# A change to a kernel

A Trainium2 kernel in raw Bass. Each change is traced through the code before it is run; then its result is given, and at the end why.

## The inputs

From the reference program:

~~~python
D_MODEL = 1024
BATCH = 1
SEQ = 2048
DEPTH = 2
DEC_BATCH = 8
DEC_SEQ = 8
PAST_LEN = 16384
PAGE_SIZE = 128
N_PAIRS = DEPTH // 2
GLA_HEADS = 4
GLA_DK = D_MODEL // 16
GLA_DV = D_MODEL // 8
GLA_RANK = 16
GLA_TAU = 16.0
RET_HEADS = 4
RET_DK = D_MODEL // 16
RET_DV = D_MODEL // 8
AB_CHUNK = 64
ROPE_BASE = 10000.0
GDN_HEADS = 8
GDN_DK = D_MODEL // 8
GDN_DV = D_MODEL // 8
CONV_W = 4
CONV_CH = GDN_HEADS * (2 * GDN_DK + GDN_DV)
GDN_CHUNK = 64
EPS = 1e-6
kernel_name = "hybrid_gla_retnet_gdn_adaln_step"
F32 = jnp.float32
_drawn_inputs = setup_inputs
def setup_inputs(seed: int = 0) -> dict:
    key = jax.random.key(seed)
    ks = jax.random.split(key, 24)
    nrm = jax.random.normal
    n_ab = 2 * GLA_HEADS * GLA_DK + 2 * GLA_HEADS * GLA_DV + GLA_RANK + 2 * RET_HEADS * RET_DK + 2 * RET_HEADS * RET_DV
    w_ab = GLA_HEADS * GLA_DV + RET_HEADS * RET_DV
    n_c = CONV_CH + GDN_HEADS * GDN_DV + 2 * GDN_HEADS
    w_c = GDN_HEADS * GDN_DV
    dt = jnp.exp(jax.random.uniform(ks[20], (N_PAIRS, GDN_HEADS), minval=np.log(1e-3), maxval=np.log(1e-1)))
    return {
        "x_prompt": nrm(ks[0], (BATCH, SEQ, D_MODEL), F32),
        "x_sample": nrm(ks[1], (DEC_BATCH, DEC_SEQ, D_MODEL), F32),
        "state_gla": 0.1 * nrm(ks[2], (N_PAIRS, DEC_BATCH, GLA_HEADS, GLA_DK, GLA_DV), F32),
        "state_ret": 0.1 * nrm(ks[3], (N_PAIRS, DEC_BATCH, RET_HEADS, RET_DK, RET_DV), F32),
        "state_delta": 0.1 * nrm(ks[4], (N_PAIRS, DEC_BATCH, GDN_HEADS, GDN_DK, GDN_DV), F32),
        "state_conv": nrm(ks[5], (N_PAIRS, DEC_BATCH, CONV_W - 1, CONV_CH), F32),
        "c_prompt": nrm(ks[6], (BATCH, D_MODEL), F32),
        "c_sample": nrm(ks[7], (DEC_BATCH, D_MODEL), F32),
        "w_ada": nrm(ks[8], (DEPTH, D_MODEL, 3 * D_MODEL), F32) * D_MODEL ** -0.5,
        "b_ada": 0.02 * nrm(ks[9], (DEPTH, 3 * D_MODEL), F32),
        "g_pre": 1.0 + 0.02 * nrm(ks[10], (DEPTH, D_MODEL), F32),
        "g_post": 1.0 + 0.02 * nrm(ks[11], (DEPTH, D_MODEL), F32),
        "w_in_ab": nrm(ks[12], (N_PAIRS, D_MODEL, n_ab), F32) * D_MODEL ** -0.5,
        "w_gla_gate_up": nrm(ks[13], (N_PAIRS, GLA_RANK, GLA_HEADS * GLA_DK), F32) * GLA_RANK ** -0.5,
        "b_gla_gate": 0.1 * nrm(ks[14], (N_PAIRS, GLA_HEADS * GLA_DK), F32),
        "g_norm_gla": 1.0 + 0.02 * nrm(ks[15], (N_PAIRS, GLA_DV), F32),
        "g_norm_ret": 1.0 + 0.02 * nrm(ks[16], (N_PAIRS, RET_DV), F32),
        "w_out_ab": nrm(ks[17], (N_PAIRS, w_ab, D_MODEL), F32) * w_ab ** -0.5,
        "w_in_c": nrm(ks[18], (N_PAIRS, D_MODEL, n_c), F32) * D_MODEL ** -0.5,
        "conv_c": nrm(ks[19], (N_PAIRS, CONV_W, CONV_CH), F32) * CONV_W ** -0.5,
        "a_log_c": jnp.log(jax.random.uniform(ks[21], (N_PAIRS, GDN_HEADS), minval=1.0, maxval=16.0)),
        "dt_bias_c": dt + jnp.log(-jnp.expm1(-dt)),
        "g_norm_c": 1.0 + 0.02 * nrm(ks[22], (N_PAIRS, GDN_DV), F32),
        "w_out_c": nrm(ks[23], (N_PAIRS, w_c, D_MODEL), F32) * w_c ** -0.5,
    }
def setup_inputs(seed=0):
    import zlib
    import numpy as np
    out = dict(_drawn_inputs(seed))
    spreads = {}
    factors = {'g_post': 3.959, 'g_norm_gla': 5.89, 'g_norm_ret': 5.768, 'g_norm_c': 7.105}
    for name, (base, spread) in spreads.items():
        noise = np.random.default_rng([zlib.crc32(name.encode()), seed]).standard_normal(out[name].shape)
        drawn = base * np.exp(spread * noise) if base else spread * noise
        out[name] = __import__('jax').numpy.asarray(drawn.astype(out[name].dtype))
    for name, factor in factors.items():
        out[name] = (out[name] * factor).astype(out[name].dtype)
    return out
~~~

## The kernel

This version passes the check below. Parts that the changes do not touch are left out, as marked.

~~~python
from contextlib import ExitStack
import numpy as np
import concourse.bass as bass
from concourse import mybir
F32 = mybir.dt.float32
BF16, F16 = mybir.dt.bfloat16, mybir.dt.float16
ALU = mybir.AluOpType
ACT = mybir.ActivationFunctionType
P = 128
D = 1024
KT = D // P
BLK = 512
# ... lines 13 to 25 left out
HB = 64
C9 = 1 + NSEQ
LEVELS = (2, 4, 8, 16, 32)
# ... lines 29 to 81 left out
def bc(ap, shape):
    return ap.to_broadcast(shape)
# ... lines 84 to 101 left out
class Steps:
# ... lines 103 to 106 left out
    def link(self, ins, tick=None):
# ... lines 108 to 110 left out
        if tick:
            self.eng.sem_inc(tick, 1)
# ... lines 113 to 117 left out
def wait_apart(eng, sem, value, tick):
    wait(eng, sem, value)
    eng.sem_inc(tick, 1)
# ... lines 121 to 146 left out
class Cond:
# ... lines 148 to 150 left out
        self.w, self.mod, self.gpre, self.gpost, self.gp, self.gs, self.cT = w, mod, gpre, gpost, gp, gs, cT
# ... lines 152 to 156 left out
        self.small_in, self.mm, self.chain, self.mod_ready = s("c_small_in"), s("c_mm"), s("c_chain"), s("c_mod_ready")
# ... lines 158 to 163 left out
    def load(self, eng, n):
        if n >= self.ring:
            eng.wait_ge(self.mm, n - self.ring + 1)
        src = self.io["w_ada"][self.layer].rearrange("(k p) n -> p k n", p=P)[:, :, n * 512:(n + 1) * 512]
        eng.dma_start(self.w[n % self.ring], src).then_inc(self.w_in[n % self.ring], 16)
    def load_halves(self, eng, j):
        if 2 * j >= self.ring:
            eng.wait_ge(self.mm, 2 * j - self.ring + 2)
# ... lines 172 to 183 left out
    def pair(self, pe, j, ks=range(KT)):
# ... lines 185 to 187 left out
        before = [i for i in range(j) if self.psM[i] is self.psM[j]]
# ... lines 189 to 196 left out
        if KT - 1 in ks:
            last.then_inc(self.mm, 2)
    def add(self, dve, n):
        part = self.part(n)
        dve.wait_ge(self.mm, n + 1)
# ... lines 202 to 236 left out
    def gates(self, act, js=range(4)):
        for j in js:
            act.wait_ge(self.spread, j + 1)
            dst, rows = (self.gp, P) if j < 2 else (self.gs, NS)
            act.activation(dst[:, (j % 2) * 512:(j % 2 + 1) * 512], self.psG[j][0:rows, :], ACT.Copy).then_inc(self.gate_ready, 1)
    def store(self, sp):
# ... lines 243 to 245 left out
        sp.dma_start(self.io["gate_s"][self.layer], self.gs).then_inc(self.out, 16)
class Prep:
    def __init__(self, nc, ph, layer, x_prompt, x_sample, modT, ident, nt, pst, keep, room=None):
        self.nc, self.layer, self.xp, self.xs, self.modT, self.ident, self.nt = nc, layer, x_prompt, x_sample, modT, ident, nt
# ... lines 250 to 266 left out
        self.half_set, self.tick = s("half_set"), s("tick")
# ... lines 268 to 272 left out
    def square(self, act, t, par, half, n, junk=None):
# ... lines 274 to 294 left out
    def rstd(self, pool, t, par, n):
        wait_apart(pool, self.sq, t + 1, self.tick)
# ... lines 297 to 310 left out
    def raw_low(self, act, t):
        act.wait_ge(self.tr, t + 1)
        dst = self.room[:, 0:4, t * P:(t + 1) * P]
        act.activation(dst, self.pst[0][:].rearrange("p (k n) -> p k n", n=P), ACT.Copy).then_inc(self.hf_a, 1)
# ... lines 315 to 318 left out
    def first_low(self, act, modT_ready, m_a, m_v, hi):
# ... lines 320 to 326 left out
        def upper(k):
            act.wait_ge(m_v if k % 2 else m_a, k // 2 + 1)
            act.activation(h[0][:, k, :], raw[:, k, :], ACT.Copy).then_inc(hi, 1)
# ... lines 330 to 394 left out
    def split_hi(self, act, t, low, col, n, room):
# ... lines 396 to 398 left out
        act.activation(room[0][:, :, col:col + n], self.hf[:, :, 0:n], ACT.Copy).then_inc(self.hi_done, 1)
# ... lines 400 to 403 left out
class Weights:
# ... lines 405 to 417 left out
    def hi(self, act, u, load=True):
        if load:
            self.load(act, u + self.slots - 1)
        if u < len(self.units):
            c0, m = self.units[u]
            act.wait_ge(self.stage_in[u % self.slots], 16 * (u // self.slots + 1))
            act.activation(self.place(0, c0, m), self.stage[u % self.slots][:, :, 0:m], ACT.Copy).then_inc(self.hi_done, 1)
# ... lines 425 to 430 left out
class RowWeights:
# ... lines 432 to 443 left out
    def hi(self, act, u):
# ... lines 445 to 447 left out
        act.activation(self.w[0][:, self.at(u), :], self.stage[u % 2], ACT.Copy).then_inc(self.hi_done, 1)
# ... lines 449 to 456 left out
def product(nc, dst, lhs, rhs, before=lambda k: None):
# ... lines 458 to 462 left out
def phase_in_ab(nc, io, modT, seq):
# ... lines 464 to 466 left out
    tab0 = io["raw"].enter_context(nc.sbuf_tensor("tab0", [P, width(first_names)], F32))
    io["keep32"] = io["keep"].enter_context(nc.sbuf_tensor("keep32", [P, 8 * D], F32))
    ph = Phase(nc, "inab")
    nb, nt = seq // BLK, seq // P
    names = ["reset", "reset_s", "dec", "dec_s", "retd", "retd_s"]
    tab = ph.sb("tab", [P, width(names)])
    tv = {**table_views(tab0, first_names), **table_views(tab, names)}
# ... lines 474 to 492 left out
    bank = ph.banks([f"b{i}" for i in range(RING)])
# ... lines 494 to 510 left out
    mm, evac = ph.sem("mm"), ph.sem("evac")
# ... lines 512 to 536 left out
    TURN = (4, 10, 18, 24)
    SQUARE, LOW, HI = (1, 7, 15, 20), (5, 15, 19, 25), (8, 17, 22, 28)
# ... lines 539 to 549 left out
    def _(sp):
# ... lines 551 to 628 left out
        sp.wait_ge(mm, G * nb)
# ... lines 630 to 641 left out
    def _(pool):
# ... lines 643 to 647 left out
        pool.wait_ge(cond.mm, 4)
# ... lines 649 to 670 left out
    def _(act):
# ... lines 672 to 674 left out
        act.activation(cT[:], bank[3][:, 0:KT * C9].rearrange("p (k c) -> p k c", c=C9), ACT.Copy).then_inc(cT_ready, 1)
# ... lines 676 to 697 left out
        def groups(b, n, next_square, first=False, rows_at={}):
            chain.turn(2 * b)
            for q, g in enumerate(order(n)):
                src = bank[q % RING]
                act.wait_ge(mm, b * G + q + 1)
                if g == 0:
                    wait(act, centred, b)
                    wait(act, decays, b)
                    act.activation(glr[:, 0:n], src[:, 0:n], ACT.Copy).then_inc(evac, 1)
                elif g < 5:
                    if g == 1:
                        act.wait_ge(u_free, b + 1)
                    act.activation(u[:, g - 1, 0:n], src[:, 0:n], ACT.Copy).then_inc(evac, 1)
                elif g < 7:
                    act.activation(y[:, g - 5, 0:n], src[:, 0:n], ACT.Identity, bias=bgu[:, g - 5:g - 4]).then_inc(evac, 1)
                elif g < 11:
                    if g == 7:
                        act.wait_ge(r_free, b + 1)
                    act.activation(r[:, g - 7, 0:n], src[:, 0:n], ACT.Copy).then_inc(evac, 1)
                else:
                    j = g - 15
                    act.wait_ge(vz_out[j % 4], 16 * (b * TPB + j // 4 + 1))
                    act.activation(vz[:, j % 4, :], src[:], ACT.Copy if j < (2 * TPB if n == BLK else 1) else ACT.Silu).then_inc(evac, 1)
# ... lines 721 to 762 left out
    def _(dve):
# ... lines 764 to 783 left out
        def work(b, n, next_tiles):
# ... lines 785 to 802 left out
            if n == BLK:
                l8 = l[:].rearrange("p g (t n) -> p (g t) n", n=P)
                y8 = y[:].rearrange("p g (t n) -> p (g t) n", n=P)
                dve.tensor_tensor(y8, l8, bc(l8[:, :, P // 2 - 1:P // 2], [P, 2 * TPB, P]), ALU.subtract).then_inc(centred, 1)
# ... lines 807 to 834 left out
            else:
                dve.tensor_tensor(r[:, :, 0:n], r[:, :, 0:n], tv["dec_s"].rearrange("p (g n) -> p g n", n=NS), ALU.mult).then_inc(r_done, 1)
# ... lines 837 to 845 left out
    def _(pe):
# ... lines 847 to 868 left out
        def groups(b, n, next_tiles, first=False):
# ... lines 870 to 872 left out
            for q, g in enumerate(order(n)):
# ... lines 874 to 906 left out
                last.then_inc(mm, 1)
# ... lines 908 to 917 left out
class Finish:
# ... lines 919 to 936 left out
        self.half_set, self.tick = s("half_set"), s("tick")
# ... lines 938 to 944 left out
    def project(self, pe, t, n, half, heads=range(H)):
# ... lines 946 to 958 left out
    def rstd(self, pool, t, n):
        pool.wait_ge(self.sq, 2 * t + 2)
        pool.tensor_tensor(self.ms[0:n, 0:1], self.ss[0:n, 0:1], self.ss[0:n, 1:2], ALU.add).then_inc(self.ms1, 1)
        wait_apart(pool, self.ms1, t + 1, self.tick)
# ... lines 963 to 1019 left out
class Early:
# ... lines 1021 to 1027 left out
        self.x_in, self.sq, self.msd, self.rsd, self.xnd, self.tr, self.done, self.tick = (
            s(f"e_{n}") for n in ("x_in", "square", "mean", "rstd", "normed", "turned", "raw", "tick"))
# ... lines 1030 to 1037 left out
    def rstd(self, pool, t):
        wait_apart(pool, self.sq, t + 1, self.tick)
# ... lines 1040 to 1042 left out
    def norm(self, act, t):
        act.wait_ge(self.rsd, t + 1)
        act.activation(self.xn, self.x, ACT.Copy, scale=self.rs[:, t:t + 1]).then_inc(self.xnd, 1)
# ... lines 1046 to 1056 left out
    def scale_low(self, act):
# ... lines 1058 to 1064 left out
        for k in range(KT):
# ... lines 1066 to 1068 left out
            act.activation(self.h[0][:, k, :], self.tmp[k % 4], ACT.Copy).then_inc(self.hi, 1)
# ... lines 1070 to 1089 left out
def phase_mix_ab(nc, io, seq):
    stage_next = io["stage_next"] = io["keep"].enter_context(nc.sbuf_tensor("stage_next", [P, KT, 512], F32))
    ph = Phase(nc, "mixab")
    nt = seq // P
    names = ["incl", "incl_s", "seq", "eye_h"]
    tab = ph.sb("tab", [P, width(names)])
    tv = {**io["first_tables"], **table_views(tab, names)}
# ... lines 1097 to 1106 left out
    S = ph.sb("S", [P, PAIRS, DV])
# ... lines 1108 to 1122 left out
    turned, ktok_ready, scored, masked, s1_ready, o_done = s("k_turned"), s("ktok_ready"), s("scored"), s("masked"), s("s1_ready"), s("o_done")
# ... lines 1124 to 1128 left out
    fin = Finish(nc, ph, (y0, y1), None, None, io["x1"], io["x1_s"], io["rows_out"])
# ... lines 1130 to 1166 left out
    def _(sp):
# ... lines 1168 to 1205 left out
        sp.wait_ge(cond.mm, 4)
# ... lines 1207 to 1222 left out
    def _(pool):
# ... lines 1224 to 1229 left out
        def rstd(t, n):
            wait_apart(pool, var_ready, t + 1, fin.tick)
# ... lines 1232 to 1250 left out
    def _(act):
        def ktok_copy(t, n):
            act.wait_ge(turned, t + 1)
            wait(act, kv_done, t)
            act.activation(ktok[0:n], kv0[0:n, :].rearrange("p (g c) -> p g c", g=PAIRS), ACT.Copy).then_inc(ktok_ready, 1)
# ... lines 1256 to 1305 left out
    def _(dve):
# ... lines 1307 to 1319 left out
        def decay_in(t, par, half):
# ... lines 1321 to 1323 left out
            dve.tensor_tensor(S1[:], S[:], bc(dec[par][:, 0:4].unsqueeze(2), [P, PAIRS, DV]), ALU.mult).then_inc(s1_ready, 1)
# ... lines 1325 to 1346 left out
        def update(t, par):
            dve.wait_ge(kv_done, t + 1)
            chain.link(dve.tensor_tensor(U[:], S1[:], kv1[:].rearrange("p (g d) -> p g d", g=PAIRS), ALU.add))
            dve.tensor_tensor(S[:], U[:], bc(dec[par][:, 4:8].unsqueeze(2), [P, PAIRS, DV]), ALU.mult).then_inc(state_ready, 1)
# ... lines 1351 to 1382 left out
        def by_sequence(p):
            dve.tensor_tensor(vm[p % 2][:], bc(v[0][0:NS, 2 * p:2 * p + 2, :].rearrange("n h d -> n (h d)").unsqueeze(1), [NS, NSEQ, 2 * DV]),
                              bc(tv["seq"][0:NS, :].unsqueeze(2), [NS, NSEQ, 2 * DV]), ALU.mult).then_inc(vm_ready, 1)
# ... lines 1386 to 1407 left out
        for p in range(PAIRS):
# ... lines 1409 to 1413 left out
            dve.tensor_tensor(Ss[p][:], Ss[p][:], bc(dec_s[:, p, :].unsqueeze(2), [P, NSEQ, DV]), ALU.mult).then_inc(state_ready, 1)
# ... lines 1415 to 1421 left out
        dve.tensor_copy(eye2.rearrange("p (e c) -> p e c", e=2), bc(tv["eye_h"].unsqueeze(1), [P, 2, HB])).then_inc(eye_ready, 1)
# ... lines 1423 to 1426 left out
    def _(pe):
        ident = tv["ident"]
        def turn_k(t, par, half, n):
            pe.wait_ge(tile_in[par], 64 * (half + 1))
            wait(pe, ktok_ready, t)
            for p in range(PAIRS):
                last = nc.tensor.transpose(kv0[0:n, p * P:(p + 1) * P], qk[par][:, 4 + p, 0:n], ident)
            last.then_inc(turned, 1)
        def scores(t, par):
            wait_apart(pe, oT_ready, t - 1, fin.tick)
# ... lines 1437 to 1456 left out
        def key_values(t, par):
            pe.wait_ge(ktok_ready, t + 1)
# ... lines 1459 to 1496 left out
        q, half = qk[0], nt // 2
# ... lines 1498 to 1522 left out
        pe.wait_ge(ktok_ready, nt + 1)
# ... lines 1524 to 1550 left out
def phase_in_c(nc, io, modT, seq):
    ph = Phase(nc, "inc")
    nb, nt = seq // BLK, seq // P
    names = ["incl", "incl_s", "sel_ab"]
    tab = ph.sb("tab", [P, width(names)])
    tv = {**io["first_tables"], **table_views(tab, names)}
    UNITS = [(i * P, min(P, N_C - i * P)) for i in range((N_C + P - 1) // P)]
    stages, rows = in_c_stages(io["stage_next"])
# ... lines 1559 to 1573 left out
    bank = ph.banks([f"b{i}" for i in range(RING)])
# ... lines 1575 to 1579 left out
    zero, mm, evac, conv_done, silu_done = s("zero"), s("mm"), s("evac"), s("conv_done"), s("silu_done")
# ... lines 1581 to 1596 left out
    TURN, SQUARE, LOW, HI = (5, 11, 17, 23), (1, 7, 13, 19), (6, 12, 18, 24), (9, 15, 21, 27)
# ... lines 1598 to 1617 left out
    def _(sp):
# ... lines 1619 to 1623 left out
        sp.dma_start(alog[:, 0, :], io["a_log_c"].unsqueeze(0).to_broadcast([P, H])).then_inc(small_in, 16)
        sp.dma_start(alog[:, 1, :], io["dt_bias_c"].unsqueeze(0).to_broadcast([P, H])).then_inc(small_in, 16)
# ... lines 1626 to 1651 left out
        sp.wait_ge(mm, G * (nb - 1))
# ... lines 1653 to 1707 left out
    def _(act):
# ... lines 1709 to 1718 left out
        def groups(b, next_square, first=False, final=False):
# ... lines 1720 to 1723 left out
            for g, label in enumerate(ORDER):
                src = bank[(b * G + g) % RING]
                act.wait_ge(mm, b * G + g + 1)
                if g < NCH:
                    act.wait_ge(conv_done, NCH * b + g + 1)
                    act.activation(ub[g % 2][:, CONV - 1:], src[:], ACT.Copy).then_inc(evac, 1)
                else:
# ... lines 1731 to 1734 left out
                    elif j == 2 * TPB:
                        act.wait_ge(z_out[0], 16 * (TPB * b + TPB + 1))
                        act.activation(zb[0][:], src[:], ACT.Copy).then_inc(evac, 1)
# ... lines 1738 to 1740 left out
                if final and g in TAIL:
                    k = TAIL.index(g)
                    act.wait_ge(tail_turned, k + 1)
                    for e in range(2):
                        act.activation(tails[2 * k + e][0:CONV - 1, :], ext[e][0:CONV - 1, :], ACT.Copy).then_inc(tail_ready, 1)
# ... lines 1746 to 1766 left out
        act.activation(ab[0:NS, nt, :], bank[0][0:NS, 0:16], ACT.Copy).then_inc(ab_ready, 1)
# ... lines 1768 to 1778 left out
        def take(j):
            act.wait_ge(s_mm, j + 1)
            act.activation(ut[j], pair_bank[j][:], ACT.Copy).then_inc(ut_ready, 1)
# ... lines 1782 to 1807 left out
    def _(dve):
# ... lines 1809 to 1842 left out
        dve.tensor_tensor(tmp[0], ab[:, :, H:], bc(alog[:, 1:2, :], [P, nt + 1, H]), ALU.add).then_inc(sp_ready, 1)
# ... lines 1844 to 1876 left out
    def _(pe):
# ... lines 1878 to 1896 left out
        def groups(b, next_tiles, final=False):
# ... lines 1898 to 1902 left out
            for g, label in enumerate(ORDER):
# ... lines 1904 to 1926 left out
                last.then_inc(mm, 1)
# ... lines 1928 to 1945 left out
        def pair(dst, c0, ks=range(KT)):
# ... lines 1947 to 1965 left out
        for j in range(2):
            pair(pair_bank[j], j * 1024).then_inc(s_mm, 1)
        turned(0)
        pair(pair_bank[2], 2 * 1024).then_inc(s_mm, 1)
# ... lines 1970 to 1978 left out
        pair(bank[2], 3 * 1024, range(KT // 2, KT)).then_inc(s_z, 1)
        pe.wait_ge(us_ready, 2)
        nc.tensor.matmul(pst[1][0:nt * H, 0:P], prep.xn[:, 3 * NG:3 * NG + nt * H], tv["incl"], start=True, stop=True)
        nc.tensor.matmul(bank[0][0:H, 0:NS], tmp[3][0:NS, nt, :], tv["incl_s"][0:NS, 0:NS], start=True, stop=True).then_inc(cum, 1)
    ph.end()
    io["keep"].close()
def phase_mix_c(nc, io, seq):
    ph = Phase(nc, "mixc")
    nt = seq // P
    names, tab = delta_tables(io)
    tv = table_views(tab, names)
# ... lines 1990 to 1997 left out
    mat = {n: ph.sb(n, [P, H, P]) for n in ("vtok", "segw", "BT", "attn", "N", "X", "vn", "o1", "o", "S")}
    vtok, segw, BT, attn, N, X, vn, o1, o, S = mat.values()
    vd = X
    N0, T = ph.sb("N0", [P, H, HB]), ph.sb("T", [P, H, HB])
    Y64, sqk, sqq = N0, segw, attn
    lv = ph.sb("levels", [P, 2 * len(LEVELS), H, HB])
    BTm = {w: lv[:, 2 * i, :, :] for i, w in enumerate(reversed(LEVELS))}
    Y = {w: lv[:, 2 * i + 1, :, :] for i, w in enumerate(reversed(LEVELS))}
# ... lines 2006 to 2013 left out
    so = ph.sb("so", [P, H])
    A0, A1, B0, B1, C0, C1, y0, y1 = ph.banks(["A0", "A1", "B0", "B1", "C0", "C1", "y0", "y1"])
# ... lines 2016 to 2024 stand in the diff
    gate_in, gn_in, oT_hi, init = s("gate_in"), s("gn_in"), s("oT_hi"), s("init")
    tile_in, rows_in, z_in = ([s(f"{n}{i}") for i in range(2)] for n in ("tile_in", "rows_in", "z_in"))
    k_turned, q_turned, v_turned, k_sq, q_sq = s("k_turned"), s("q_turned"), s("v_turned"), s("k_square"), s("q_square")
    ktok_ready, v_ready, k_eps, k_rs, k_rs2, wk_ready, ik_ready = (s(n) for n in (
# ... lines 2029 to 2038 stand in the diff
    o_sq, so_ready, on_ready, o_turned, oT_ready, pool_chain = (s(n) for n in (
        "o_square", "so_ready", "on_ready", "o_turned", "oT_ready", "pool_chain"))
    s_in, s_out, rq_eps, rq_ready, kq_ready, rt_mm, ekl_ready, s_decayed, kseq_ready, room_clear, again_in = (s(n) for n in (
        "s_in", "s_out", "rq_eps", "rq_ready", "kq_ready", "rt_mm", "ekl_ready", "s_decayed", "kseq_ready", "room_clear", "again_in"))
    fin = Finish(nc, ph, (y0, y1), io["w_out_c"], [Ss[:, h] for h in range(H)], io["y_prompt"][0], io["y_sample"].rearrange("s l d -> (s l) d"))
# ... lines 2044 to 2050 stand in the diff
        return slice(4 * g, 4 * g + 4)
    def heads(g):
        return [(i, 4 * g + i) for i in range(4)]
    def blocks(ap, w, odd):
        return ap.rearrange("p h (m e w) -> p h m e w", e=2, w=w)[:, :, :, odd, :]
    def nth(t, g, per=1, k=0):
        return 2 * per * t + 2 * k + g + 1
# ... lines 2058 to 2067 left out
    eye2, eye_ready = N0[:, 0:2, :], s("eye_ready")
    R = (A[1], B[1])
    SHORT = LEVELS[:2]
    @block.sync
    def _(sp):
        def columns(t, n):
            return bass.ts(t, P) if n == P else slice(seq, seq + NS)
# ... lines 2075 to 2077 left out
        def load_rows(t, par, n):
            rows = io["brow"][bass.ts(t, H), :] if n == P else io["brow_s"]
            sp.dma_start(seg[par][:, :, 0:n], rows.unsqueeze(0).to_broadcast([P, H, n])).then_inc(rows_in[par], 16)
# ... lines 2081 to 2121 left out
        sp.dma_start(col[0][HB:HB + NS, :], io["col1"][seq:seq + NS, :]).then_inc(again_in, 16)
# ... lines 2123 to 2138 left out
    def _(pool):
# ... lines 2140 to 2169 left out
        def decayed_values(t, par):
            for g in GRP:
                pool.wait_ge(vn_ready, nth(t, g))
                pool.tensor_tensor(vd[:, gs(g), :], vn[:, gs(g), :], bc(seg[par][:, gs(g), P - 1:P], [P, 4, DV]), ALU.mult).then_inc(vd_ready, 1)
        def masked_levels(t, n, widths):
            pool.wait_ge(bt_ready, nth(t, 1))
            for w in widths:
                pool.tensor_tensor(BTm[w][0:n], BT[0:n, :, 0:HB], bc(tv[f"pick{w}"][0:n].unsqueeze(1), [n, H, HB]), ALU.mult
                                   ).then_inc(btm_ready, 1)
# ... lines 2179 to 2183 left out
        def out_norms(t, n, base):
            chain.turn(base)
            for g in GRP:
                c = gs(g)
                pool.wait_ge(o_sq, nth(t, g))
                wait_apart(pool, rq_ready, t + 1, fin.tick)
# ... lines 2190 to 2196 left out
        def sample_norms(base):
            chain.turn(base)
            pool.wait_ge(o_sq, nth(nt, 1))
            wait_apart(pool, rq_ready, nt + 1, fin.tick)
# ... lines 2201 to 2218 left out
        def body(t, par, base, next_half, x_half, n2=P):
# ... lines 2220 to 2228 left out
            if n2 != P:
                pool.wait_ge(tn_mm, nth(t, 1, NL, NL - 1))
# ... lines 2231 to 2249 left out
        pool.wait_ge(ktok_ready, nth(nt, 1))
# ... lines 2251 to 2261 left out
    def _(act):
        def weights_hi(units):
            for u in units:
                act.wait_ge(fin.weights.stage_in[u], 16)
                act.activation(fin.weights.w[0][:, :, u * P:(u + 1) * P], fin.weights.stage[u][:], ACT.Copy).then_inc(fin.weights.hi_done, 1)
# ... lines 2267 to 2274 left out
                               ).then_inc(ebl_ready, 1)
        def decays(t, par, n, g):
# ... lines 2277 to 2283 stand in the diff
        def key_copy(t, par, n, g):
            act.activation(ktok[par][0:n, gs(g), :], B[g][0:n], ACT.Copy).then_inc(ktok_ready, 1)
        def query_squares(t, n):
            wait(act, rq_eps, t)
            for g in GRP:
                act.wait_ge(q_turned, nth(t, g))
# ... lines 2290 to 2312 stand in the diff
            for k in range(1, len(widths)):
                evacuate(t, k - 1, 1, halves, widths)
# ... lines 2315 to 2317 left out
        def across(t):
            act.wait_ge(y64_mm, t + 1)
            act.activation(Y64[HALF[1]], L64Y[HALF[1]], ACT.Copy, scale=-1.0).then_inc(y64_ready, 1)
        def first_outputs(t, n, par):
            for g in GRP:
                act.wait_ge(o1_mm, nth(t, g))
                for i, h in heads(g):
                    last = act.activation(o1[0:n, h, :], C[g][0:n, i, :], ACT.Copy, scale=col[par][0:n, 16 + h:17 + h])
                last.then_inc(o1_ready, 1)
        def new_values(t, n, par):
            act.wait_ge(wk_ready, t + 1)
            for g in GRP:
                act.wait_ge(v_mm, nth(t, g))
                for i, h in heads(g):
                    last = act.activation(vn[0:n, h, :], A[g][0:n, i, :], ACT.Copy, scale=wk[par][0:n, h:h + 1])
                last.then_inc(vn_ready, 1)
        def out_squares(t, n, junk=sqk):
            for g in GRP:
# ... lines 2336 to 2339 left out
        def oT_copy(t, n):
            for g in GRP:
                act.wait_ge(o_turned, nth(t, g))
                act.activation(fin.oT_hi[:, gs(g), 0:n], yv[g][:, :, 0:n], ACT.Copy, scale=gn[:, 0:1]).then_inc(oT_hi, 1)
        def body(t, par, next_half, n2=P):
            early = t if isinstance(t, int) else 2
            nxt = 1 - par
            def beside(k):
# ... lines 2348 to 2350 left out
                    weights_hi([3 + k])
                if k >= 3:
# ... lines 2353 to 2379 stand in the diff
        act.wait_ge(gn_in, 16)
        body(1, 1, 1)
# ... lines 2382 to 2386 left out
        def past_outputs(g):
            act.wait_ge(rt_mm, 4 * (g + 1))
            for i, h in heads(g):
                last = act.activation(vn[HB:HB + NS, h, :], R[g][HB:HB + NS, i, :], ACT.Copy, scale=col[0][HB:HB + NS, 16 + h:17 + h])
            last.then_inc(o1_ready, 1)
        levels(nt, LOW, SHORT, lambda k: fin.square(act, nt - 2, P, 1) if k == 0 else None)
# ... lines 2393 to 2403 left out
    def _(dve):
        for w in LEVELS:
            last = dve.tensor_copy(Y[w][:], bc(tv["eye_h"].unsqueeze(1), [P, H, HB]))
        last.then_inc(y_init, 1)
# ... lines 2408 to 2410 left out
        dve.tensor_tensor(seg[0][:], seg[0][:], bc(col[0][:, 8:16].unsqueeze(2), [P, H, P]), ALU.subtract).then_inc(lsub, 1)
        dve.wait_ge(lsub, 1)
        dve.tensor_tensor(seg[0][:], seg[0][:], bc(tv["neg"].unsqueeze(1), [P, H, P]), ALU.add).then_inc(lseg_ready, 1)
        dve.wait_ge(y_init, 1)
        def scaled_values(t, n):
            for g in GRP:
                dve.wait_ge(ik_ready, t + 1)
                dve.wait_ge(v_turned, nth(t, g))
                dve.tensor_tensor(vtok[0:n, gs(g), :], C[g][0:n], bc(ik[0:n, gs(g)].unsqueeze(2), [n, 4, P]), ALU.mult).then_inc(v_ready, 1)
        def key_products(t, par, n, halves):
            for g in GRP:
                dve.wait_ge(segw_ready, nth(t, g))
                dve.wait_ge(gram, nth(t, g))
                for e in halves:
                    rows, n_c = HALF[e], (n if e == 0 else HB)
                    last = dve.tensor_tensor(BT[rows, gs(g), 0:n_c], B[g][rows, :, e * HB:e * HB + n_c],
                                             segw[rows, gs(g), e * HB:e * HB + n_c], ALU.mult)
                last.then_inc(bt_ready, 1)
            for g in GRP:
                dve.wait_ge(bt_ready, nth(t, g))
                dve.tensor_tensor(N0[0:n, gs(g), :], BT[0:n, gs(g), 0:HB], bc(tv["pick1"][0:n].unsqueeze(1), [n, 4, HB]), ALU.mult
                                  ).then_inc(n0_half, 1)
            for g in GRP:
                dve.wait_ge(n0_half, nth(t, g))
                dve.tensor_tensor(N0[0:n, gs(g), :], N0[0:n, gs(g), :], bc(tv["eye_h"][0:n].unsqueeze(1), [n, 4, HB]), ALU.add
                                  ).then_inc(n0_ready, 1)
            for g in GRP:
                dve.wait_ge(n0_ready, nth(t, g))
                dve.transpose(T[0:n, gs(g), :].rearrange("p h c -> p (h c)"), N0[0:n, gs(g), :].rearrange("p h c -> p (h c)")
                              ).then_inc(t0_ready, 1)
        def attention(t, par, n):
            for g in GRP:
                dve.wait_ge(qk_done, nth(t, g))
# ... lines 2444 to 2475 stand in the diff
        def corrected(t, par, n, bank):
            for g in GRP:
# ... lines 2478 to 2486 left out
        def output(t, n, bank):
            for g in GRP:
                dve.wait_ge(o2_mm, nth(t, g))
                dve.wait_ge(o1_ready, nth(t, g))
                dve.tensor_tensor(o[0:n, gs(g), :], bank[g][0:n], o1[0:n, gs(g), :], ALU.add).then_inc(o_ready, 1)
        def state(t, par):
            for g in GRP:
# ... lines 2494 to 2517 left out
        def body(t, par, z_half, n2=P):
            early = t if isinstance(t, int) else 2
            nxt = 1 - par
# ... lines 2521 to 2535 left out
                dve.tensor_copy(attn[HALF[1], :, 0:NS], bc(tv["eye_h"][HALF[1]].unsqueeze(1), [HB, H, NS]))
# ... lines 2537 to 2558 left out
        def decayed_state(h):
            dve.wait_ge(rt_mm, h + 1)
            dve.tensor_tensor(Ss[:, h], Ss[:, h], bc(ebl_s[:, h, :].unsqueeze(2), [P, NSEQ, DV]), ALU.mult).then_inc(s_decayed, 1)
# ... lines 2562 to 2565 left out
                last = dve.tensor_tensor(part, part, (A, C)[h % 2][i], ALU.add)
            last.then_inc(state_ready, 1)
        for h in range(3):
# ... lines 2569 to 2576 stand in the diff
        for h in range(SLOTS, H):
            place_keys(h)
        gated(nt - 2, P, 0)
# ... lines 2580 to 2586 stand in the diff
            decayed_state(h)
        oT_rest(nt - 1, P)
        corrected(nt, 0, NS, R)
# ... lines 2590 to 2592 left out
        for g in GRP:
# ... lines 2594 to 2597 left out
        for g in GRP:
            dve.wait_ge(o2_mm, nth(nt, g))
            dve.tensor_copy(o[0:NS, gs(g), :], B[g][0:NS]).then_inc(o_ready, 1)
# ... lines 2601 to 2613 left out
    def _(pe):
        mm, turn = nc.tensor.matmul, nc.tensor.transpose
        def project(t, n, part):
# ... lines 2617 to 2631 stand in the diff
        def turn_v(t, par, n):
            for g in GRP:
                wait(pe, o1_ready, nth(t - 1, g) if not isinstance(t, int) or t else 0)
# ... lines 2635 to 2637 left out
        def turn_q(t, par, n):
            for g in GRP:
# ... lines 2640 to 2643 left out
        def query_keys(t, par, n):
            for g in GRP:
                pe.wait_ge(q_sq, nth(t, g))
                for i, h in heads(g):
                    last = mm(B[g][0:n, i, 0:n], qkv[par][:, 8 + h, 0:n], qkv[par][:, h, 0:n], start=True, stop=True)
                last.then_inc(qk_done, 1)
        def turn_o(t, n):
            wait(pe, fin.gated, t)
            for g in GRP:
                pe.wait_ge(on_ready, nth(t, g))
# ... lines 2654 to 2693 stand in the diff
                pe.wait_ge(o_ready, nth(t - 1, 1))
                pe.wait_ge(state_ready, nth(t - 1, 1))
            pe.wait_ge(v_ready, nth(t, 1))
# ... lines 2697 to 2699 left out
            pe.wait_ge(attn_ready, nth(t, 1))
# ... lines 2701 to 2704 left out
                tn_products(t, k - 1, 1, halves, widths)
                tn_products(t, k, 0, halves, widths)
                y_product(t, k, 1, halves, widths)
# ... lines 2708 to 2725 stand in the diff
                last.then_inc(o1_mm, 1)
        def state_keys(t, par):
            for g in GRP:
                if g == 1:
                    pe.wait_ge(n64_ready, t + 1)
                for i, h in heads(g):
                    last = mm(A[g][:, i, :], qkv[par][:, 8 + h, :], S[:, h, :], start=True, stop=True)
                last.then_inc(r_mm, 1)
        def values(t, n):
            for g in GRP:
                pe.wait_ge(x_ready, nth(t, g))
                for i, h in heads(g):
                    last = mm(A[g][0:n, i, :], N[0:n, h, 0:n], X[0:n, h, :], start=True, stop=True)
                last.then_inc(v_mm, 1)
        def attend(t, n, bank):
            for g in GRP:
                pe.wait_ge(vn_ready, nth(t, g))
                for i, h in heads(g):
                    last = mm(bank[g][0:n, i, :], attn[0:n, h, 0:n], vn[0:n, h, :], start=True, stop=True)
                last.then_inc(o2_mm, 1)
        def states(t, par):
            for g in GRP:
                pe.wait_ge(v_ready, nth(t + 1, g))
                pe.wait_ge(vd_ready, nth(t, g))
                for i, h in heads(g):
                    last = mm(C[g][:, i, :], ktok[par][:, h, :], vd[:, h, :], start=True, stop=True)
                last.then_inc(s_mm, 1)
        def body(t):
            par, nxt = t % 2, 1 - t % 2
            half, n2 = (t + 1) // 2, P if t + 1 < nt else NS
            def beside(k):
# ... lines 2757 to 2765 stand in the diff
                turn_o(t - 1, P)
            across_n(t)
            state_keys(t, par)
            grams(t + 1, nxt, n2)
# ... lines 2770 to 2774 left out
            turn_v(t + 1, nxt, n2)
# ... lines 2776 to 2779 left out
            turn_q(t + 1, nxt, n2)
            if t >= 1:
                fin.project(pe, t - 1, P, 1, range(0, 4))
# ... lines 2783 to 2789 stand in the diff
        turn_q(0, 0, P)
        query_keys(0, 0, P)
        pe.wait_ge(init, 1)
        pe.wait_ge(y_init, 1)
        for t in range(nt):
            body(t)
        def past(h):
            pe.wait_ge(kq_ready, h + 1)
            for q_ in range(NSEQ):
                last = mm(R[h // 4][:, h % 4, :], kq[h % SLOTS][:, q_, :], Ss[:, h, q_, :], start=q_ == 0, stop=q_ == NSEQ - 1)
            last.then_inc(rt_mm, 1)
        def sample_attend():
            for g in GRP:
                pe.wait_ge(vn_ready, nth(nt, g))
                pe.wait_ge(o1_ready, nth(nt, g))
                for i, h in heads(g):
                    last = mm(B[g][0:NS, i, :], attn[:, h, 0:NS], vn[:, h, :], start=True, stop=True)
                last.then_inc(o2_mm, 1)
        def sample_state(h):
# ... lines 2809 to 2812 left out
            for q_ in range(NSEQ):
                last = mm((A, C)[h % 2][q_ // 4][:, q_ % 4, :], kseq[h][:, q_, :], vd[0:NS, h, :], start=True, stop=True)
# ... lines 2815 to 2819 left out
        y_product(nt, 0, 0, LOW, SHORT)
        y_product(nt, 0, 1, LOW, SHORT)
        fin.project(pe, nt - 2, P, 1, [6, 7])
        past(0)
        pe.wait_ge(attn_ready, nth(nt, 1))
        tn_products(nt, 0, 0, LOW, SHORT)
        past(1)
        y_product(nt, 1, 0, LOW, SHORT)
        tn_products(nt, 0, 1, LOW, SHORT)
        past(2)
        tn_products(nt, 1, 0, LOW, SHORT)
        y_product(nt, 1, 1, LOW, SHORT)
        past(3)
        tn_products(nt, 1, 1, LOW, SHORT)
        past(4)
        past(5)
        turn_o(nt - 1, P)
        past(6)
# ... lines 2838 to 2844 stand in the diff
        project(nt - 1, P, 2)
        project(nt - 1, P, 3)
# ... lines 2847 to 2900 left out
~~~

## The check

Each version is built for the chip and then run in the instruction-level simulator with its race detector on. The run must end, and the outputs must be finite and agree with the reference within bounds. A version can fail by a data race, a semaphore race, a deadlock, NaN or inf, wrong values, a read of memory that it has not written, or a refusal by the build. The simulator fills memory that was never written with NaN and refuses most reads of bytes that still belong to an earlier tile.

## Change 1, to the kernel above

~~~diff
--- before.py
+++ after.py
@@ -2016,9 +2016,9 @@
     view = lambda bank: bank[:].rearrange("p (h c) -> p h c", h=4)
     A, B, C, yv = ([view(x) for x in pair] for pair in ((A0, A1), (B0, B1), (C0, C1), (y0, y1)))
     half_view = lambda bank: bank[:].rearrange("p (h c) -> p h c", h=H)
-    LY = [[half_view(x)[:, 0:4] for x in pair] for pair in ((A0, A1), (C0, C1))]
-    LT = [[half_view(x)[:, 0:4] for x in pair] for pair in ((B0, B1), (C0, C1))]
-    LN = [[half_view(x)[:, 4:8] for x in pair] for pair in ((B0, B1), (C0, C1))]
+    LY = [half_view(x)[:, 0:4] for x in (A0, C0)]
+    LT = [half_view(x)[:, 0:4] for x in (B0, C1)]
+    LN = [half_view(x)[:, 4:8] for x in (B0, C1)]
     L64Y, L64N = half_view(A0), half_view(A1)
     Ss = ph.sb("Ss", [P, H, NSEQ, DV])
     s = ph.sem
@@ -2029,10 +2029,10 @@
         "ktok_ready", "v_ready", "k_eps", "k_rs", "k_rs2", "wk_ready", "ik_ready"))
     gram, qk_done, ebl_ready, lsub, lseg_ready, seg_ready, segw_ready, bt_ready, attn_ready = (s(n) for n in (
         "gram", "qk_done", "ebl_ready", "lsub", "lseg_ready", "seg_ready", "segw_ready", "bt_ready", "attn_ready"))
-    n0_half, n0_ready, t0_ready, n0_copied, btm_ready, y_init = (s(n) for n in (
-        "n0_half", "n0_ready", "t0_ready", "n0_copied", "btm_ready", "y_init"))
-    y_mm, y_ready, tn_mm, t_lo, t_hi, n_ready, n1_hi = (s(n) for n in (
-        "y_mm", "y_ready", "tn_mm", "t_lo", "t_hi", "n_ready", "n1_hi"))
+    n0_half, n0_ready, t0_ready, btm_ready, y_init = (s(n) for n in (
+        "n0_half", "n0_ready", "t0_ready", "btm_ready", "y_init"))
+    y_mm, y_ready, tn_mm, t_copied, n_turned, n_low, n_high = (s(n) for n in (
+        "y_mm", "y_ready", "tn_mm", "t_copied", "n_turned", "n_low", "n_high"))
     y64_mm, y64_ready, n64_mm, n64_ready = s("y64_mm"), s("y64_ready"), s("n64_mm"), s("n64_ready")
     r_mm, o1_mm, x_ready, o1_ready, v_mm, vn_ready, vd_ready, o2_mm, s_mm, o_ready, state_ready = (s(n) for n in (
         "r_mm", "o1_mm", "x_ready", "o1_ready", "v_mm", "vn_ready", "vd_ready", "o2_mm", "s_mm", "o_ready", "state_ready"))
@@ -2044,7 +2044,7 @@
     block = ph.block()
     NL = len(LEVELS)
     UNITS = D // P
-    GRP = (0, 1)
+    GRP, KEY_GRP = (0, 1), (1, 0)
     HALF = (slice(0, HB), slice(HB, P))
     BOTH, LOW = (0, 1), (0,)
     def gs(g):
@@ -2277,7 +2277,7 @@
             act.wait_ge(lseg_ready, t + 1)
             act.activation(seg[par][0:n, gs(g), 0:n], seg[par][0:n, gs(g), 0:n], ACT.Exp).then_inc(seg_ready, 1)
         def key_squares(t, par, n, g):
-            act.wait_ge(k_turned, nth(t, g))
+            act.wait_ge(k_turned, nth(t, KEY_GRP[g]))
             for i, h in heads(g):
                 last = act.activation(sqk[0:n, h, :], B[g][0:n, i, :], ACT.Square, accum_out=ss[0:n, 0, h:h + 1])
             last.then_inc(k_sq, 1)
@@ -2290,23 +2290,15 @@
                 for i, h in heads(g):
                     last = act.activation(sqq[0:n, h, :], B[g][0:n, i, :], ACT.Square, accum_out=ss[0:n, 1, h:h + 1])
                 last.then_inc(q_sq, 1)
-        def first_inverse(t, halves):
-            for g in GRP:
-                act.wait_ge(n0_ready, nth(t, g))
-                for e in halves:
-                    last = act.activation(N[HALF[e], gs(g), HALF[e]], N0[HALF[e], gs(g), :], ACT.Copy)
-                last.then_inc(n0_copied, 1)
         def evacuate(t, k, g, halves, widths):
             w = widths[k]
-            final = k == len(widths) - 1
+            last_width = k == len(widths) - 1
             act.wait_ge(tn_mm, nth(t, g, NL, k))
-            if not final or w == LEVELS[-1]:
-                act.activation(blocks(T[HALF[0], gs(g), :], w, 0), blocks(LT[g][0][HALF[0]], w, 0), ACT.Copy).then_inc(t_lo, 1)
-            if not final and g == 0 and 1 in halves:
-                act.wait_ge(t_hi, nth(t, g, NL - 1, k))
-            for e in halves if g == 0 else LOW:
-                last = act.activation(blocks(N[HALF[e], gs(g), HALF[e]], w, 1), blocks(LN[g][e][HALF[e]], w, 1), ACT.Copy)
-            last.then_inc(n_ready, 1)
+            if not last_width or w == LEVELS[-1]:
+                rows = HALF[0] if last_width or halves == LOW else slice(0, P)
+                act.activation(blocks(T[rows, gs(g), :], w, 0), blocks(LT[g][rows], w, 0), ACT.Copy).then_inc(t_copied, 1)
+            if last_width:
+                act.activation(N[HALF[0], gs(g), HALF[0]], LN[g][HALF[0]], ACT.Copy).then_inc(n_low, 1)
         def levels(t, halves, widths, beside=lambda k: None):
             evacuate(t, 0, 0, halves, widths)
             beside(0)
@@ -2353,27 +2345,25 @@
                     decays(t + 1, nxt, n2, k - 3)
             last_decay(t + 1, nxt, next_half, n2)
             levels(t, BOTH, LEVELS, beside)
+            key_squares(t + 1, nxt, n2, 1)
+            across(t)
+            key_copy(t + 1, nxt, n2, 1)
             key_squares(t + 1, nxt, n2, 0)
-            across(t)
             key_copy(t + 1, nxt, n2, 0)
-            key_squares(t + 1, nxt, n2, 1)
-            key_copy(t + 1, nxt, n2, 1)
             if early >= 1:
                 oT_copy(t - 1, P)
             first_outputs(t, P, par)
             new_values(t, P, par)
-            first_inverse(t + 1, BOTH if n2 == P else LOW)
             out_squares(t, P)
             if early >= 1:
                 fin.square(act, t - 1, P, 0)
             query_squares(t + 1, n2)
-        for g in GRP:
+        for g in KEY_GRP:
             key_squares(0, 0, P, g)
             key_copy(0, 0, P, g)
         last_decay(0, 0, 0, P)
         for g in GRP:
             decays(0, 0, P, g)
-        first_inverse(0, BOTH)
         query_squares(0, P)
         weights_hi(range(3))
         body(0, 0, 0)
@@ -2444,32 +2434,31 @@
                 dve.tensor_tensor(attn[0:n, gs(g), 0:n], B[g][0:n, :, 0:n], seg[par][0:n, gs(g), 0:n], ALU.mult).then_inc(attn_ready, 1)
         def y_part(t, k, g, halves, widths):
             w = widths[k]
-            eye = blocks(tv["eye_h"].unsqueeze(1), w, 0)
+            rows = HALF[0] if halves == LOW else slice(0, P)
+            eye = blocks(tv["eye_h"][rows].unsqueeze(1), w, 0)
             dve.wait_ge(y_mm, nth(t, g, NL, k))
-            for e in halves:
-                rows = HALF[e]
-                last = dve.tensor_tensor(blocks(Y[w][rows, gs(g), :], w, 0), blocks(LY[g][e][rows], w, 0),
-                                         bc(eye[rows], [HB, 4, HB // (2 * w), w]), ALU.add)
-            last.then_inc(y_ready, 1)
-        def t_part(t, k, g, halves, widths):
-            w = widths[k]
-            if 1 in halves and k < len(widths) - 1:
+            dve.tensor_tensor(blocks(Y[w][rows, gs(g), :], w, 0), blocks(LY[g][rows], w, 0),
+                              bc(eye, [HB if halves == LOW else P, 4, HB // (2 * w), w]), ALU.add).then_inc(y_ready, 1)
+        def n_part(t, k, g, halves, widths):
+            if k < len(widths) - 1:
+                rows = HALF[0] if halves == LOW else slice(0, P)
+                dve.wait_ge(t_copied, nth(t, g, NL, k))
+                dve.transpose(N0[rows, gs(g), :].rearrange("p h c -> p (h c)"), T[rows, gs(g), :].rearrange("p h c -> p (h c)")
+                              ).then_inc(n_turned, 1)
+            elif 1 in halves:
                 dve.wait_ge(tn_mm, nth(t, g, NL, k))
-                dve.tensor_copy(blocks(T[HALF[1], gs(g), :], w, 0), blocks(LT[g][1][HALF[1]], w, 0)).then_inc(t_hi, 1)
-            if 1 in halves and g == 1:
-                dve.wait_ge(tn_mm, nth(t, g, NL, k))
-                dve.tensor_copy(blocks(N[HALF[1], gs(g), HALF[1]], w, 1), blocks(LN[g][1][HALF[1]], w, 1)).then_inc(n1_hi, 1)
+                dve.tensor_copy(N[HALF[1], gs(g), HALF[1]], LN[g][HALF[1]]).then_inc(n_high, 1)
         def levels(t, halves, widths, beside=lambda k: None):
             y_part(t, 0, 0, halves, widths)
             y_part(t, 0, 1, halves, widths)
-            t_part(t, 0, 0, halves, widths)
+            n_part(t, 0, 0, halves, widths)
             for k in range(1, len(widths)):
                 y_part(t, k, 0, halves, widths)
-                t_part(t, k - 1, 1, halves, widths)
+                n_part(t, k - 1, 1, halves, widths)
                 beside(k)
-                t_part(t, k, 0, halves, widths)
+                n_part(t, k, 0, halves, widths)
                 y_part(t, k, 1, halves, widths)
-            t_part(t, len(widths) - 1, 1, halves, widths)
+            n_part(t, len(widths) - 1, 1, halves, widths)
         def across(t):
             dve.wait_ge(n64_mm, t + 1)
             dve.tensor_copy(N[HALF[0], :, HALF[1]], L64N[HALF[0]]).then_inc(n64_ready, 1)
@@ -2569,8 +2558,10 @@
             place_keys(h)
         y_part(nt, 0, 0, LOW, SHORT)
         y_part(nt, 0, 1, LOW, SHORT)
+        n_part(nt, 0, 0, LOW, SHORT)
         for h in range(3, SLOTS):
             place_keys(h)
+        n_part(nt, 0, 1, LOW, SHORT)
         gate(nt - 1, 1, nt // 2 - 1, P)
         y_part(nt, 1, 0, LOW, SHORT)
         y_part(nt, 1, 1, LOW, SHORT)
@@ -2580,7 +2571,7 @@
         gated(nt - 2, P, 1)
         last8 = seg[0][0:NS, :, 0:NS].rearrange("p h (s l) -> p h s l", l=LSEQ)[:, :, :, LSEQ - 1]
         dve.tensor_reduce(ekl[0:NS, :], last8, mybir.AxisListType.X, ALU.add).then_inc(s_decayed, 1)
-        dve.wait_ge(n0_copied, nth(nt, 1))
+        dve.wait_ge(tn_mm, nth(nt, 1, NL, 1))
         dve.wait_ge(t0_ready, nth(nt, 1))
         dve.tensor_copy(eye2, bc(tv["eye_h"].unsqueeze(1), [P, 2, HB])).then_inc(eye_ready, 1)
         for h in range(4):
@@ -2617,15 +2608,17 @@
             fin.project(pe, t, n, part // 2, range(4 * (part % 2), 4 * (part % 2) + 4))
         def turn_k(t, par, half, n, g):
             pe.wait_ge(tile_in[par], 32 * (half + 1) if not isinstance(t, int) or t else 16)
-            if t:
-                pe.wait_ge(t_lo, nth(t - 1, 0, NL, NL - 1))
-                pe.wait_ge(n_ready, nth(t - 1, 0, NL, NL - 1))
+            if t and g == 1:
+                pe.wait_ge(attn_ready, nth(t - 1, 1))
+            elif t:
+                pe.wait_ge(t_copied, nth(t - 1, 0, NL, NL - 1))
+                inverse_ready(t - 1, 0)
             for i, h in heads(g):
                 last = turn(B[g][0:n, i, :], qkv[par][:, 8 + h, 0:n], ident)
             last.then_inc(k_turned, 1)
         def grams(t, par, n):
             for g in GRP:
-                pe.wait_ge(ktok_ready, nth(t, g))
+                pe.wait_ge(ktok_ready, nth(t, KEY_GRP[g]))
                 for i, h in heads(g):
                     last = mm(B[g][0:n, i, 0:n], qkv[par][:, 8 + h, 0:n], qkv[par][:, 8 + h, 0:n], start=True, stop=True)
                 last.then_inc(gram, 1)
@@ -2654,40 +2647,36 @@
                 for i, h in heads(g):
                     last = turn(yv[g][:, i, 0:n], o[0:n, h, :], ident[0:n, 0:n])
                 last.then_inc(o_turned, 1)
-        def evacuated(t, k, g, halves):
-            pe.wait_ge(n_ready, nth(t, g, NL, k))
-            if g == 1 and 1 in halves:
-                pe.wait_ge(n1_hi, NL * t + k + 1)
+        def inverse_ready(t, g):
+            pe.wait_ge(n_low, nth(t, g))
+            pe.wait_ge(n_high, nth(t, g))
         def y_product(t, k, g, halves, widths):
             w = widths[k]
             pe.wait_ge(btm_ready, NL * t + k + 1)
             if k == 0:
                 wait_apart(pe, t0_ready, nth(t, g), fin.tick)
             else:
-                if 1 in halves:
-                    pe.wait_ge(t_hi, nth(t, g, NL - 1, k - 1))
-                if g == 1:
-                    evacuated(t, k - 1, g, halves)
-                wait_apart(pe, t_lo, nth(t, g, NL, k - 1), fin.tick)
+                wait_apart(pe, t_copied, nth(t, g, NL, k - 1), fin.tick)
             for i, h in heads(g):
                 for e in halves:
                     rows = HALF[e]
-                    last = mm(LY[g][e][rows, i, :], BTm[w][rows, h, :], T[rows, h, :], start=True, stop=True)
+                    last = mm(LY[g][rows, i, :], BTm[w][rows, h, :], T[rows, h, :], start=True, stop=True)
             last.then_inc(y_mm, 1)
         def tn_products(t, k, g, halves, widths):
             w = widths[k]
-            final = k == len(widths) - 1
+            last_width = k == len(widths) - 1
             if k == 0:
-                pe.wait_ge(n0_copied, nth(t, g))
+                pe.wait_ge(n0_ready, nth(t, g))
             else:
-                evacuated(t, k - 1, g, halves)
+                pe.wait_ge(n_turned, nth(t, g, NL - 1, k - 1))
             wait_apart(pe, y_ready, nth(t, g, NL, k), fin.tick)
             for i, h in heads(g):
                 for e in halves:
                     rows = HALF[e]
-                    if not final or (w == LEVELS[-1] and e == 0):
-                        mm(LT[g][e][rows, i, :], N[rows, h, rows], Y[w][rows, h, :], start=True, stop=True)
-                    last = mm(LN[g][e][rows, i, :], Y[w][rows, h, :], N[rows, h, rows], start=True, stop=True)
+                    if not last_width or (w == LEVELS[-1] and e == 0):
+                        last = mm(LT[g][rows, i, :], N0[rows, h, :], Y[w][rows, h, :], start=True, stop=True)
+                    if last_width:
+                        last = mm(LN[g][rows, i, :], Y[w][rows, h, :], N0[rows, h, :], start=True, stop=True)
             last.then_inc(tn_mm, 1)
         def levels(t, halves, widths, beside):
             if t:
@@ -2708,18 +2697,19 @@
             beside(2)
             tn_products(t, len(widths) - 1, 1, halves, widths)
         def across_y(t):
-            wait_apart(pe, t_lo, nth(t, 1, NL, NL - 1), fin.tick)
+            wait_apart(pe, t_copied, nth(t, 1, NL, NL - 1), fin.tick)
             for h in range(H):
                 last = mm(L64Y[HALF[1], h, :], BT[HALF[0], h, HALF[1]], T[HALF[0], h, :], start=True, stop=True)
             last.then_inc(y64_mm, 1)
         def across_n(t):
-            evacuated(t, NL - 1, 1, BOTH)
+            for g in GRP:
+                inverse_ready(t, g)
             wait_apart(pe, y64_ready, t + 1, fin.tick)
             for h in range(H):
                 last = mm(L64N[HALF[0], h, :], Y64[HALF[1], h, :], N[HALF[1], h, HALF[1]], start=True, stop=True)
             last.then_inc(n64_mm, 1)
         def state_outputs(t, par):
-            evacuated(t, NL - 1, 1, BOTH)
+            inverse_ready(t, 1)
             for g in GRP:
                 for i, h in heads(g):
                     last = mm(C[g][:, i, :], qkv[par][:, h, :], S[:, h, :], start=True, stop=True)
@@ -2757,9 +2747,9 @@
                 if k < 2 and t >= 2:
                     fin.project(pe, t - 2, P, 1, [6 + k])
                 if k == 2:
-                    turn_k(t + 1, nxt, half, n2, 0)
+                    turn_k(t + 1, nxt, half, n2, 1)
             levels(t, BOTH, LEVELS, beside)
-            turn_k(t + 1, nxt, half, n2, 1)
+            turn_k(t + 1, nxt, half, n2, 0)
             across_y(t)
             state_outputs(t, par)
             if t >= 1:
@@ -2783,7 +2773,7 @@
             query_keys(t + 1, nxt, n2)
             if t >= 1:
                 fin.project(pe, t - 1, P, 1, range(4, 6))
-        for g in GRP:
+        for g in KEY_GRP:
             turn_k(0, 0, 0, P, g)
         turn_v(0, 0, P)
         grams(0, 0, P)
@@ -2838,7 +2828,7 @@
         past(7)
         pe.wait_ge(oT_ready, nth(nt - 1, 1))
         project(nt - 1, P, 0)
-        pe.wait_ge(n_ready, nth(nt, 1, NL, 1))
+        pe.wait_ge(n_low, nth(nt, 1))
         values(nt, NS)
         project(nt - 1, P, 1)
         sample_attend()
~~~

### Trace

**Step 1. Hunks in order.**
- Views: `LY` is A0/C0, `LT` and `LN` are the two column halves of B0/C1, one bank for both partition halves.
- Semaphores: `n0_copied`, `t_lo`, `t_hi`, `n_ready`, `n1_hi` go; `t_copied`, `n_turned`, `n_low`, `n_high` come. `KEY_GRP = (1, 0)`.
- ACT: `key_squares` waits by `KEY_GRP`; `first_inverse` goes; `evacuate` copies T on up to 128 rows, and N low only at the last width; body takes group 1 keys first.
- DVE: `y_part` is one instruction; `n_part` transposes T into N0, or copies N high at the end; the tail gains two `n_part` calls; the eye2 wait becomes `tn_mm`.
- PE: `turn_k`, `grams`, `inverse_ready`, `y_product`, `tn_products`, `across_*`, `state_outputs`, call order, tail wait on `n_low`.

**Step 2. Is the algebra the same?** Y[w] has eye in its odd column blocks (`y_init`), and LY plus eye in the even ones. `LT` = N0ᵀY, and T keeps its odd column blocks, which equals T·eye. N is Tᵀ, so N0 = transpose(T). The DVE transpose works on independent 32×32 blocks. After k=0 (w=2) the diagonal blocks have size 4, after k=3 (w=16) size 32. `n_part` transposes only for k<4, so nothing nonzero lies outside the diagonal 32-blocks. Width 32 takes `LN` = YᵀN0 by matmul. That is the full 64×64 inverse, including the even columns which the old code left in N, so the whole-half copy is right. In the tail SHORT is (2, 4): one transpose, then LN at w=4. Correct.

**Step 3. Counts.** With NL=5, t=0: `t_copied` for (k,g) is 2k+g+1, incremented k=0..4 for both groups, since the last width is 32: 10 per tile. ACT runs (0,0),(0,1),(1,0)…(4,1), which is rising order. `n_turned` uses NL-1: 8 per tile, and DVE issues k<4 only, in the order (0,0),(0,1),(1,0)…(3,1). `n_low` and `n_high` rise by 2 per tile. At t=1 `n_turned` for k=0,g=0 is 9, after 8. At t=nt `n_turned` needs 8nt+1 and 8nt+2, given by the two added tail calls. `n_high` has no increment at nt; does anything wait there? `inverse_ready` is reached with t at most nt-1, and the tail waits only `n_low` 2nt+2, given by `evacuate(nt,1,1)`. Closed.

**Step 4. Deadlock in the levels?** A middle trip, k=2. DVE: `y_part(2,0)`, `n_part(1,1)`, `n_part(2,0)`, `y_part(2,1)`. PE: `y_product(2,0)` needs `t_copied(1,0)`; `tn_products(1,1)` needs `n_turned(0,1)`, issued at k=1, and `y_ready(1,1)`; `tn_products(2,0)` needs `n_turned(1,0)`, also from the k=1 trip; `y_product(2,1)` needs `t_copied(1,1)`. Every need points backwards. The last trip ends with `n_part(4,0)` then `y_part(4,1)`, and `n_part(4,1)` follows the loop; the two `n_part` calls each wait `tn_mm` only.
Tail: `n_part(nt,0,0)` makes DVE wait past `fin.project(nt-2)` and `past(0)`, whose key is placed by the earlier h<3 calls. `n_part(nt,0,1)` waits `tn_products(0,1)`, before `past(2)`. Does the project need DVE's later gates? The old `y_part(nt,1,0)` already needed that project, ahead of `gated(nt-2,P,0)`; only `gate(nt-1,…)` moved after such a wait, and PE reaches `turn_o(nt-1)`, the visible consumer of that tile's gated output path, much later. The body of `gate` and of `project` is left out. No cycle on the printed lines.

**Step 5. T and N0 in SBUF.** ACT rewrites T at k after `tn_mm(k)`. Earlier readers: PE `y_product(k)`, in order before it, and DVE's transpose at k-1, whose `n_turned` PE awaited in `tn_products(k)`. DVE rewrites N0 after `t_copied(k)`, which follows `tn_mm(k)`, so its PE reader is done. DVE reading its own `t0_ready` output in T is ordered by the chain T→PE→ACT→`t_copied`, not by queue order. Y64 is N0: ACT writes its high half after `y64_mm`, later than both last `tn_products`. Next tile's N0 writes wait `gram`, after `across_n`. The rewritten T waits the same, and `across_y` and `turn_k` have awaited both last `t_copied`. eye2 overwrites N0 after `tn_mm(nt,1,k=1)`, its last matmul read. Ordered.

**Step 6. N.** ACT writes low, DVE writes high, disjoint. `values(t-1)` read N before this tile's `tn_mm`. `across_n` awaits both groups of both, `state_keys` awaits `n64_ready`. The removed `first_inverse` supplied N at k=0; now `tn_products` reads N0 with `n0_ready`, written by DVE on all rows needed.

**Step 7. PSUM reuse.** `y_product(k,1)` on C0: its reader `y_part(k-1,1)` is awaited as `y_ready` in `tn_products(k-1,1)`; LT is in C1, so the dropped wait had guarded an overlap that no longer exists. B0 at k is free by `t_copied(k-1,0)`. For k=0, B0 was read by attention: `attn_ready, nth(t, 1)` stands before. `turn_k(t+1,…,1)` inside the levels writes B1, which holds no LT now; its last reader is attention, awaited. `turn_k(…,0)` awaits `t_copied(4,0)`, `n_low`, `n_high` for B0. `state_outputs` overwrites C1 after `across_y`'s `t_copied(4,1)` and `inverse_ready(t, 1)`. A0 in `across_y` follows `y_ready(4,0)`.

**Step 8. Key order.** PE turns group 1 first: `k_turned` 2t+1 is group 1 and `nth(t, KEY_GRP[1])` = 2t+1. Group 0 waits 2t+2. `grams` group 0 waits `ktok_ready` 2t+2, group 1 then 2t+1, already met. The Pool wait on `ktok_ready` takes `nth(nt, 1)`, both groups. Omitted `k_sq` consumers cannot be checked.

**Step 9. Bank sharing across engines.** At k=4 ACT reads B0 on partitions 0–63 while DVE may read B0 on 64–127. The PSUM page of the Trainium skill says different quadrants of one bank run clean. For k<4 only ACT reads. Adjacent matmuls for e=0 and e=1 now target one bank from different row tiles, on outputs 0–63 and 64–127. The same page measures the error for one bank × quadrant, yet quotes AWS's wider warning about row tiles in one bank. The quadrants differ, so by the measured rule this holds; it is the residual doubt. Each matmul has `start=True`, so clearing bits harms no group.

**Step 10. Operands.** `y_part` takes PSUM plus an SBUF table, both starting at partition 0, shape [128,4,m,w]. The transpose is fp32 over [128,256] or [64,256], multiples of 32, as in the T creation. Legal.

**Step 11. Weighing.** No unmet wait, miscounted semaphore or stale read is found. The riskiest new access is the matmul pair of both row tiles into one bank, with the ACT and DVE reads of its halves; disjoint quadrants close it. For data, the riskiest is `n_part` rewriting N0, closed by `dve.wait_ge(t_copied, …)`. The forecast is a pass, with a bank conflict as the main alternative.

Verdict before the run: it passes the check (chance of passing: 80 in 100).

### Result

The version passed the check. It also gave the right result on a Trainium2 chip.

## Why change 1 passed

A near version failed with a data race:

~~~text
PsumBankConflict: PSUM bank conflict (core 0): Activation READ(mixc_B0) and the earlier DVE READ(mixc_B0) both use PSUM bank 2, partitions 0-31, and nothing orders them: the earlier instruction is DVE instruction #1626 and engine Activation is only synchronized with DVE instructions through #1624.
Prior Instruction I-14970 : DVE StreamTranspose wait:S[mixc_tn_mm]>=1 out=[dt.float32@mixc_N0_set:[[512, 128], [1, 256]]] in=[dt.float32@mixc_B0_set:[[512, 128], [1, 256]]]  update:S[mixc_n_turned]++1
[cut]
~~~

From that version to this one:

~~~diff
--- before.py
+++ after.py
@@ -2020,5 +2020,4 @@
     LT = [half_view(x)[:, 0:4] for x in (B0, C1)]
     LN = [half_view(x)[:, 4:8] for x in (B0, C1)]
-    LT_flat = [x[:, 0:4 * HB] for x in (B0, C1)]
     L64Y, L64N = half_view(A0), half_view(A1)
     Ss = ph.sb("Ss", [P, H, NSEQ, DV])
@@ -2444,6 +2443,7 @@
             if k < len(widths) - 1:
                 rows = HALF[0] if halves == LOW else slice(0, P)
-                dve.wait_ge(tn_mm, nth(t, g, NL, k))
-                dve.transpose(N0[rows, gs(g), :].rearrange("p h c -> p (h c)"), LT_flat[g][rows]).then_inc(n_turned, 1)
+                dve.wait_ge(t_copied, nth(t, g, NL, k))
+                dve.transpose(N0[rows, gs(g), :].rearrange("p h c -> p (h c)"), T[rows, gs(g), :].rearrange("p h c -> p (h c)")
+                              ).then_inc(n_turned, 1)
             elif 1 in halves:
                 dve.wait_ge(tn_mm, nth(t, g, NL, k))
~~~

After `tn_products`, the T product sits in B0 (group 0) or C1 (group 1), and two engines want it. ACT copies it into `T` in `evacuate`, and DVE needs its transpose in `N0`.

The near version let DVE read the bank directly: `dve.wait_ge(tn_mm, ...)` followed by a transpose of `LT_flat[g][rows]`. ACT starts on the same `tn_mm`. The message shows DVE `StreamTranspose` with `in=` B0 on 128 partitions and an Activation read of B0, on bank 2, partitions 0-31, unordered. The PSUM skill page decides it: two engines must not use one bank and quadrant at once, and two reads count.

Here `n_part` waits `t_copied` and transposes `T` in SBUF. Below the last width only ACT reads the product bank, so the pair is gone. The next rewrite of `T` is safe too: `evacuate` at k+1 waits `tn_mm`, and PE's `tn_products` at k+1 first waits `n_turned` of k.

At the last width both engines read the bank again, but ACT takes `HALF[0]` and DVE takes `HALF[1]`. These are different quadrants, which the same page measures as clean.

The trace in hindsight. Step 9 decided it with "For k<4 only ACT reads" and the split of partitions 0–63 and 64–127 at k=4; step 5 closed the order on `T` and `N0`.

Step 4 is false where it says "only `gate(nt-1,…)` moved after such a wait": `place_keys` for `range(3, SLOTS)` now also follows `n_part(nt, 0, 0, LOW, SHORT)`, hence the projection. It causes no cycle, since `past(0)` and `past(1)` use keys placed before it.

Steps 4 and 8 rested partly on left-out bodies (`gate`, `project`, the `k_sq` consumers); the pass settles them for the simulator. Step 9's doubt over two row tiles in one bank is answered for this kernel by the right result on the chip.

To carry over. When a PSUM result gains a second reader on another engine, check whether both start on the same matmul semaphore in the same bank and quadrant, reads included. If the second reads the SBUF copy instead, check its wait on that copy and what holds back the next rewrite.
